# A change to a kernel

A Trainium2 kernel in raw Bass. Each change is traced through the code before it is run; then its result is given, and at the end why.

## The inputs

From the reference program:

~~~python
D_MODEL = 1024
BATCH = 1
SEQ = 1024
DEPTH = 1
DEC_BATCH = 1
DEC_SEQ = 64
PAST_LEN = 1024
CHUNK = 64
N_META = 16
HEAD_DIM = 64
A_HEADS = D_MODEL // HEAD_DIM
A_KV_HEADS = A_HEADS // 8
WINDOW = 128
WIN_CHUNKS = WINDOW // CHUNK
B_HEADS = D_MODEL // HEAD_DIM
B_KV_HEADS = 1
IDX_HEADS = 8
IDX_DIM = 64
TOPK_MAX = 256
Q_BLOCK = 128
INDEX_SCALE = (IDX_HEADS * IDX_DIM) ** -0.5
D_FF = 4 * D_MODEL
META_SLOTS = 2 * A_KV_HEADS + 2 * B_KV_HEADS
SPLIT_SIZES = (A_HEADS * HEAD_DIM, A_KV_HEADS * HEAD_DIM, A_KV_HEADS * HEAD_DIM,
               B_HEADS * HEAD_DIM, B_KV_HEADS * HEAD_DIM, B_KV_HEADS * HEAD_DIM,
               IDX_HEADS * IDX_DIM, IDX_DIM, IDX_HEADS, D_MODEL, D_MODEL)
D_IN = (A_HEADS + 2 * A_KV_HEADS + B_HEADS + 2 * B_KV_HEADS) * HEAD_DIM + IDX_HEADS * IDX_DIM + IDX_DIM + IDX_HEADS + 2 * D_MODEL
EPS = 1e-6
kernel_name = "hybrid_swa_sink_dsa_stream_step"
_drawn_inputs = setup_inputs
def setup_inputs(seed: int = 0) -> dict:
    key = jax.random.key(seed)
    ks = jax.random.split(key, 20)
    f32 = jnp.float32
    win = min(WINDOW, PAST_LEN)
    nrm = lambda k, shape, sc=1.0: jax.random.normal(k, shape, f32) * sc
    gain = lambda k: 1.0 + 0.05 * jax.random.normal(k, (DEPTH, D_MODEL), f32)
    return {
        "x_prompt": nrm(ks[0], (BATCH, SEQ, D_MODEL)),
        "x_sample": nrm(ks[1], (DEC_BATCH, DEC_SEQ, D_MODEL)),
        "cache_k_a": nrm(ks[2], (DEPTH, DEC_BATCH, win, A_KV_HEADS, HEAD_DIM)),
        "cache_v_a": nrm(ks[3], (DEPTH, DEC_BATCH, win, A_KV_HEADS, HEAD_DIM)),
        "cache_k_b": nrm(ks[4], (DEPTH, DEC_BATCH, PAST_LEN, B_KV_HEADS, HEAD_DIM)),
        "cache_v_b": nrm(ks[5], (DEPTH, DEC_BATCH, PAST_LEN, B_KV_HEADS, HEAD_DIM)),
        "cache_ki_b": nrm(ks[6], (DEPTH, DEC_BATCH, PAST_LEN, IDX_DIM)),
        "cache_meta": nrm(ks[7], (DEPTH, DEC_BATCH, N_META, META_SLOTS, HEAD_DIM)),
        "meta_tokens": nrm(ks[8], (N_META, D_MODEL)),
        "g_pre_mix": gain(ks[9]),
        "w_in": nrm(ks[10], (DEPTH, D_MODEL, D_IN), D_MODEL ** -0.5),
        "attn_sinks": nrm(ks[11], (DEPTH, A_HEADS), 0.5),
        "w_o": nrm(ks[12], (DEPTH, D_MODEL, D_MODEL), D_MODEL ** -0.5),
        "g_post_mix": gain(ks[13]),
        "g_pre_mlp": gain(ks[14]),
        "w_up": nrm(ks[15], (DEPTH, D_MODEL, D_FF), D_MODEL ** -0.5),
        "w_down": nrm(ks[16], (DEPTH, D_FF, D_MODEL), D_FF ** -0.5),
        "g_post_mlp": gain(ks[17]),
    }
def setup_inputs(seed=0):
    import zlib
    import numpy as np
    out = dict(_drawn_inputs(seed))
    spreads = {}
    factors = {'attn_sinks': 6.13}
    for name, (base, spread) in spreads.items():
        noise = np.random.default_rng([zlib.crc32(name.encode()), seed]).standard_normal(out[name].shape)
        drawn = base * np.exp(spread * noise) if base else spread * noise
        out[name] = __import__('jax').numpy.asarray(drawn.astype(out[name].dtype))
    for name, factor in factors.items():
        out[name] = (out[name] * factor).astype(out[name].dtype)
    return out
~~~

## The kernel

This version passes the check below. Parts that the changes do not touch are left out, as marked.

~~~python
from contextlib import ExitStack
from dataclasses import dataclass
from itertools import count
from math import prod
import concourse.bass as bass
from concourse import mybir
F32 = mybir.dt.float32
F32R = mybir.dt.float32r
ALU = mybir.AluOpType
ACT = mybir.ActivationFunctionType
P = 128
D = 1024
KT = D // P
HD = 64
HEADS = 16
PAIRS = HEADS // 2
CHUNK = 64
N_PROMPT, N_SAMPLE, N_META = 1024, 64, 16
N_QUERY = N_PROMPT + N_SAMPLE
N_TOK = N_QUERY + N_META
TILES = 9
SAMPLE_TILE = 8
PAST = 1024
WINDOW = 128
IDX_HEADS = 8
# ... lines 26 to 28 left out
RAW, STAGE, BANKS, SCORES = 4, 3, 4, 4
# ... lines 30 to 37 left out
UNSEEN = -3.0e38
def slope(h):
    return 2.0 ** (-8.0 * (h + 1) / HEADS)
def tile_rows(t):
    return P if t < SAMPLE_TILE else N_SAMPLE
# ... lines 43 to 65 left out
X_IN = 4
def unit_cols(ch):
    return sum(n for _, n in CHUNKS[ch][1])
# ... lines 69 to 81 left out
def input_norm(nc, top, c, b2, ws, ps, w_in, x_prompt, x_sample, meta_tokens, g_pre_mix, t_scr):
    xT_hi, xT_lo, w_raw, w_hi, w_lo, stage, w_idx = (b2[n] for n in ("xT_hi", "xT_lo", "w_raw", "w_hi", "w_lo", "stage", "w_idx"))
    group_done, group_out, wi_copied, stored = (ws[n] for n in ("group_done", "group_out", "wi_copied", "stored"))
    with ExitStack() as ctx:
# ... lines 86 to 111 left out
        with nc.Block() as block:
            @block.sync
            def _(sp):
                def load_x(t):
                    if t >= X_IN:
                        sp.wait_ge(normed, t - X_IN + 1)
                    dst = x_in[:, t % X_IN, :]
                    if t < SAMPLE_TILE:
                        sp.dma_start(dst, x_prompt[0, t * P:(t + 1) * P, :]).then_inc(x_loaded[t % X_IN], 16)
                    else:
                        sp.dma_start(dst[0:N_SAMPLE], x_sample[0]).then_inc(x_loaded[t % X_IN], 16)
                        sp.dma_start(dst[N_SAMPLE:N_SAMPLE + N_META], meta_tokens).then_inc(x_loaded[t % X_IN], 16)
# ... lines 124 to 142 left out
            def _(pool):
# ... lines 144 to 158 left out
            def _(act):
# ... lines 160 to 203 left out
            def _(dve):
                for f in range(KT):
                    for half in range(2):
                        rows = slice(half * HD, (half + 1) * HD)
                        dve.memset(c["q_scale"][rows, f:f + 1], HD ** -0.5 / slope(2 * f + half))
                        dve.memset(c["neg_slope"][rows, f:f + 1], -slope(2 * f + half))
                def split_lo(t):
                    for g in range(2):
# ... lines 212 to 214 left out
                        dst = (slice(None), slice(4 * g, 4 * g + 4), toks(t))
                        dve.tensor_tensor(xT_lo[dst], src, xT_hi[dst].bitcast(F32), ALU.subtract).then_inc(lo_done, 1)
# ... lines 217 to 237 left out
            def _(pe):
# ... lines 239 to 250 left out
                def group(t):
# ... lines 252 to 255 left out
                    for k in range(KT):
# ... lines 257 to 260 left out
                        for j, (a, b) in enumerate(((x_hi, wh), (x_hi, wl), (x_lo, wh))):
# ... lines 262 to 287 left out
def keys_seen(t):
    return P * (t + 1) if t < SAMPLE_TILE else PAST + N_SAMPLE
# ... lines 290 to 295 left out
GROUP_BASE = [sum(len(groups_of(i)) for i in range(c)) for c in range(len(CHUNKS) + 1)]
BLOCKS = N_PROMPT // CHUNK + 1
SAMPLE_BLOCK = BLOCKS - 1
BAND = 3 * CHUNK
BAND_ORDER = [("meta", 0, 1, 2), (0, 1, "meta", 2), (0, "meta", 1, 2)]
# ... lines 301 to 306 stand in the diff
        for spec in specs:
            if isinstance(spec, int):
                if spec > used:
                    ctx.enter_context(nc.sbuf_tensor(f"left_out{next(PLACED)}", [P, (spec - used) // 4], F32))
# ... lines 311 to 320 left out
W_RAW_AT = FOOT + X_BYTES + 4 * HALF
Q_RAW_AT = W_RAW_AT + 4 * RAW * 512
def projection_layout(nc):
    first = [("kp", [P, 2, N_PROMPT], F32R), ("ks", [P, 2, N_QUERY], F32R), ("rel", [P, 2, N_QUERY], F32),
             ("stage", [P, STAGE, 512], F32), ("w_idx", [P, TILES, IDX_HEADS], F32)]
    out = place(nc, *first, FOOT, ("xT_hi", [P, KT, N_TOK], F32R), ("xT_lo", [P, KT, N_TOK], F32R), ("w", [P, 4, KT, 512], F32R),
                ("w_raw", [P, RAW, 512], F32), ("q_raw", [P, IDX_HEADS, P], F32), ("q_st", [P, IDX_HEADS, P], F32R),
                ("dist", [P, N_PROMPT + P], F32), ("top8", [P, 2, 8], F32), ("score", [P, SCORES, N_META + N_QUERY], F32))
# ... lines 329 to 335 left out
KEYS = [("k_a_p", [P, 2, 2, KEYS_A]), ("k_b_p", [P, 2, N_META + N_PROMPT]), ("k_a_s", [P, 2, 2, N_META + BAND]),
        ("k_b_s", [P, 2, N_META + N_QUERY])]
def unrounded_keys(nc):
    return place(nc, KEYS_FROM, *[(n + "_fp32", shape, F32) for n, shape in KEYS])
def attention_layout(nc):
    return place(nc, ("q_st_first", [P, 2, HEADS, CHUNK], F32R), ("v_a_p", [P, SAMPLE_BLOCK, 2, 2 * COL], F32),
                 ("v_a_s", [P, 2, 2 * COL], F32), ("v_b_p", [P, 9, COL], F32), ("v_b_s", [P, 9, COL], F32),
                 FOOT, ("wo_raw", [P, KT, D], F32), ("pt", [P, PT, 9, P], F32), ("probs", [P, 3, N_META + N_QUERY], F32),
# ... lines 344 to 350 stand in the diff
    cache_k_a, cache_v_a, cache_k_b, cache_v_b, cache_meta = caches
    GROUPS = key_groups(kv, raw)
    sem = lambda n: top.enter_context(nc.semaphore(n))
    xT_hi, xT_lo, w_raw, w_hi, w_lo, stage, w_idx, kp, ks, rel, q_raw, q_st, score, top8, dist = (
        b2[n] for n in ("xT_hi", "xT_lo", "w_raw", "w_hi", "w_lo", "stage", "w_idx", "kp", "ks", "rel", "q_raw", "q_st",
                        "score", "top8", "dist"))
# ... lines 357 to 361 left out
    q_loaded, q_hi_done, q_lo_done = sem("p2_q_loaded"), sem("p2_q_hi_done"), sem("p2_q_lo_done")
# ... lines 363 to 374 left out
    q_first, q_first_hi = sem("p3_q_first"), sem("p3_q_first_hi")
    FIRST_QUERIES = split_places(kv["q_st_first"], kv["q_raw3"][:, 0], 2)
    VALUES_AT = 6
    REVERSED_AT = 512
    KEY_COLS = [slice(T_KA, T_KA + HD), slice(T_KA + HD, T_KA + 2 * HD), slice(T_KB, T_KB + HD)]
    A_GROUPS = sum(not group.sample and group.a for group in GROUPS)
    PROMPT_GROUPS = sum(not group.sample for group in GROUPS)
# ... lines 382 to 386 left out
    def work_place(i):
        at = REVERSED_AT if by_removal(i) else N_META
        return score[:tile_rows(INDEX_TILES[i]), mask_slot(i + 2), at:at + keys_seen(INDEX_TILES[i])]
# ... lines 390 to 396 left out
    K_GROUPS = [(0, 4, P, kp, 0), (4, 4, P, kp, 512), (8, 4, P, ks, 0), (12, 4, P, ks, 512), (16, 1, N_SAMPLE, ks, PAST)]
    with nc.Block() as block:
        @block.sync
        def _(sp):
            def store(ch, g):
# ... lines 402 to 410 left out
                else:
                    row = QT_ROW[segs[0][0]] + f * P
                    sp.dma_start(q_scr[row:row + P, t0:t0 + n], src[:, 0:n]).then_inc(stored[u % STAGE], 16)
# ... lines 414 to 416 left out
            def load_q(i):
                t = INDEX_TILES[i]
                r = tile_rows(t)
                src = q_scr[2048:2560, t * P:t * P + r].rearrange("(h d) n -> d h n", d=HD)
                for half in range(2):
                    sp.dma_start(q_raw[half * HD:(half + 1) * HD, :, 0:r], src).then_inc(q_loaded, 16)
            def store_mask(n, t):
                sp.wait_ge(mask_ready, n + 1)
                w = N_META + keys_seen(t)
                sp.dma_start(dist_scr[t, 0:tile_rows(t), 0:w], score[:tile_rows(t), mask_slot(n), 0:w])\
                  .then_inc(mask_stored[mask_slot(n)], 16)
            sp.dma_start(kv["sinks"][:], attn_sinks[0:1, :].to_broadcast([P, HEADS])).then_inc(sinks_loaded, 16)
            all_stored(0)
            for half in range(2):
# ... lines 431 to 434 left out
                sp.dma_start(k_raw[0:N_SAMPLE, 16, half, :],
                             t_scr[N_PROMPT:N_QUERY, T_KI:T_KI + HD]).then_inc(k_loaded, 16)
# ... lines 437 to 439 left out
            def load_prompt_keys():
                for i, cols in enumerate(KEY_COLS):
                    src = t_scr[0:N_PROMPT, cols].rearrange("(j p) d -> p j d", p=P)
                    for half in range(2):
                        sp.dma_start(raw["raw_p"][:, :, i, half], src).then_inc(prompt_loaded, 16)
# ... lines 445 to 454 stand in the diff
            for ch in range(1, N_CH):
                if ch == LAST:
                    sp.wait_ge(added, IDX_HEADS * len(INDEX_TILES))
# ... lines 458 to 482 left out
        def _(act):
# ... lines 484 to 492 left out
            def evacuate(ch, g):
# ... lines 494 to 499 left out
                dst = stage[:, u % STAGE, :]
                bank = ps[:, u % BANKS, :]
                if kind == GATE:
                    by_half = dst[:n, :].rearrange("p (h b d) -> p b h d", h=2, d=HD)
                    act.activation(by_half, bank[:n, :].rearrange("p (b h d) -> p b h d", h=2, d=HD), ACT.Sigmoid).then_inc(group_out, 1)
                elif segs[0][0] == QI:
                    act.activation(dst[:, 0:n], bank[:, 0:n], ACT.Copy).then_inc(group_out, 1)
                else:
                    pair = (QT_ROW[segs[0][0]] % D) // P + f
                    act.activation(dst[:, 0:n], bank[:, 0:n], ACT.Copy,
                                   scale=c["q_scale"][:, pair:pair + 1]).then_inc(group_out, 1)
            def keys_hi(j):
                _, tiles, n, dst, col = K_GROUPS[j]
                act.wait_ge(k_turned, j + 1)
                act.activation(dst[:, 0, col:col + tiles * n], ps[:, 4 + j % 2, 0:tiles * n], ACT.Copy).then_inc(k_hi_done, 1)
# ... lines 515 to 521 left out
            def load_sample_keys():
                act.wait_ge(added, IDX_HEADS * len(INDEX_TILES))
                for i, cols in enumerate(KEY_COLS):
                    src = t_scr[N_PROMPT:N_QUERY, cols]
                    act.dma_start(raw["raw_n"][:, i], src.unsqueeze(1).to_broadcast([N_SAMPLE, 2, HD])).then_inc(sample_loaded, 16)
                    src = cache_meta[0, 0, :, (0, 1, 4)[i], :]
                    act.dma_start(raw["raw_cm"][:, i], src.unsqueeze(1).to_broadcast([N_META, 2, HD])).then_inc(sample_loaded, 16)
                for half in range(2):
                    act.dma_start(raw["raw_ca"][:, :, half], cache_k_a[0, 0]).then_inc(sample_loaded, 16)
# ... lines 531 to 537 stand in the diff
            def queries_hi(i):
                r = tile_rows(INDEX_TILES[i])
                act.wait_ge(q_loaded, 32 * (i + 1))
                if i >= 1:
                    act.wait_ge(idx_done, IDX_HEADS * i)
                act.activation(q_st[:, :, 0:r], q_raw[:, :, 0:r], ACT.Copy).then_inc(q_hi_done, 1)
# ... lines 544 to 582 left out
        def _(pool):
# ... lines 584 to 594 left out
            def queries_lo(i):
# ... lines 596 to 600 left out
                pool.tensor_tensor(q_st[HD:, :, 0:r], q_raw[HD:, :, 0:r], q_st[HD:, :, 0:r].bitcast(F32),
# ... lines 602 to 624 left out
            pool.iota(dist[:], pattern=[[-1, N_PROMPT + P]], base=N_PROMPT, channel_multiplier=1,
# ... lines 626 to 661 left out
            st, loaded = FIRST_QUERIES(slice(HD, P))
            pool.tensor_tensor(st, loaded, st.bitcast(F32), ALU.subtract)
        @block.vector
        def _(dve):
            dve.wait_ge(dist_iota, 1)
            dve.scalar_tensor_tensor(out=dist[:], in0=dist[:], scalar=-1.0, in1=dist[:], op0=ALU.mult,
# ... lines 668 to 670 left out
            for half in range(2):
                rows = slice(half * HD, (half + 1) * HD)
                first = N_PROMPT - 2 * CHUNK + half * HD
                for kind in range(3):
                    at = 0
                    for part in BAND_ORDER[kind]:
                        if part == "meta":
                            dve.memset(kv["near_a"][rows, kind, at:at + N_META], 0.0)
# ... lines 679 to 688 left out
            for t in range(2):
                n = keys_seen(t)
                dve.tensor_copy(score[:, mask_slot(t), N_META:N_META + n], dist[:, N_PROMPT - t * P:N_PROMPT - t * P + n]).then_inc(mask_ready, 1)
            for j, (_, tiles, n, dst, col) in enumerate(K_GROUPS):
                dve.wait_ge(k_hi_done, j + 1)
                dve.tensor_tensor(dst[:, 1, col:col + tiles * n], ps[:, 4 + j % 2, 0:tiles * n],
                                  dst[:, 0, col:col + tiles * n].bitcast(F32), ALU.subtract).then_inc(k_lo_done, 1)
            steps = [0, 0]
            def ready(i):
# ... lines 698 to 711 left out
                if t < SAMPLE_TILE:
                    if by_removal(i):
                        dve.memset(score[0:CHUNK, slot, REVERSED_AT:REVERSED_AT + CHUNK], -UNSEEN).then_inc(select_step[i % 2], 1)
                    else:
                        dve.memset(score[0:CHUNK, slot, N_META + n - CHUNK:N_META + n], UNSEEN).then_inc(select_step[i % 2], 1)
                    steps[i % 2] += 1
                return work
            def finish(i, work):
# ... lines 720 to 730 left out
                dve.tensor_tensor(mask, mask, dist[:r, c0:c0 + n], ALU.min).then_inc(mask_ready, 1)
            rounds = [(keys_seen(t) - TOPK if by_removal(i) else TOPK) // 8 for i, t in enumerate(INDEX_TILES)]
# ... lines 733 to 736 left out
            for at in range(max(f + n for f, n in zip(first, rounds))):
                live = [i for i in range(len(INDEX_TILES)) if first[i] <= at < first[i] + rounds[i]]
                for i in live:
                    if at == first[i]:
# ... lines 741 to 751 left out
                for i in live:
                    if at == first[i] + rounds[i] - 1:
                        finish(i, works[i])
        @block.tensor
        def _(pe):
            def group(ch, g):
# ... lines 758 to 762 left out
                for k in range(KT):
# ... lines 764 to 771 left out
                    for j, (a, b) in enumerate(terms):
                        last = pe.matmul(out, a, b, start=(k == 0 and j == 0), stop=(k == KT - 1 and j == 2))
                last.then_inc(group_done, 1)
            def turn_keys(j):
                first, tiles, n, _, _ = K_GROUPS[j]
# ... lines 777 to 796 left out
            def index_scores(i, h):
# ... lines 798 to 806 left out
                keys = kp if t < SAMPLE_TILE else ks
# ... lines 808 to 828 left out
def band_kind(b):
    if b == 0:
        return 1, 2 * CHUNK
    if b == 1:
        return 2, CHUNK
    return (0, 0) if b == SAMPLE_BLOCK else ((b - 2) % 3, 0)
def band_start(b):
    if b < 2:
# ... lines 837 to 846 stand in the diff
KV_COPIES = 13
@dataclass
class KeyGroup:
    sample: bool
# ... lines 851 to 856 left out
    places: list
    def copies(self, ps, j):
        out = []
        for a, n, times, col, step in self.places:
# ... lines 861 to 864 left out
            dst = [k[:, part, col:col + times * step].rearrange("p (r c) -> p r c", c=step)[:, :, 0:n]
                   for part, k in enumerate((self.k, self.fp32))]
# ... lines 867 to 870 left out
            out.append((*dst, src))
        return out
def key_groups(kv, raw):
    out = []
    for g in range(2):
# ... lines 876 to 878 left out
        for j in range(0, 6, 3):
            out.append(KeyGroup(False, True, raw["raw_p"][:, j:j + 3, g], 3, P, *k,
                                [(0, BAND, 2, j // 3 * 2 * PERIOD + N_META, PERIOD)]))
        out.append(KeyGroup(False, True, raw["raw_p"][:, 6:8, g], 2, P, *k,
                            [(0, BAND, 1, 4 * PERIOD + N_META, 0), (BAND, CHUNK, 1, 5 * PERIOD + N_META, 0)]))
# ... lines 884 to 887 left out
    for g in range(3):
        k = [kv[n][:, g] if g < 2 else kv[n][:] for n in (("k_a_s", "k_a_s_fp32") if g < 2 else ("k_b_s", "k_b_s_fp32"))]
        old = raw["raw_ca"][:, g:g + 1] if g < 2 else raw["raw_cb"][:]
        past = WINDOW if g < 2 else PAST
        out.append(KeyGroup(True, g < 2, raw["raw_cm"][:, g:g + 1], 1, N_META, *k, [(0, N_META, 1, 0, 0)]))
        for j in range(0, past // P, 4):
            n = min(4, past // P - j)
            out.append(KeyGroup(True, g < 2, old[:, j:j + n], n, P, *k, [(0, n * P, 1, N_META + j * P, 0)]))
        out.append(KeyGroup(True, g < 2, raw["raw_n"][:, g:g + 1], 1, N_SAMPLE, *k, [(0, N_SAMPLE, 1, N_META + past, 0)]))
    return out
VALUES = slice(1, 1 + 2 * HD)
# ... lines 899 to 904 left out
def split_places(st, loaded, blocks):
    return lambda rows: (st[rows, 0:blocks].rearrange("p e h n -> p h e n"),
                         loaded[rows, :, 0:blocks * CHUNK].rearrange("p h (e n) -> p h e n", n=CHUNK))
def banded_values(kv, t_scr):
    va, out = kv["v_a_p"], []
    cols_a, meta = slice(T_VA, T_VA + 2 * HD), slice(N_QUERY, N_TOK)
    def window(blocks, col, n, token, done):
        first, count = blocks
        while n:
# ... lines 914 to 917 left out
            else:
                src = t_scr[token:token + BAND * count, cols_a].rearrange("(i r) d -> r i d", r=BAND)
# ... lines 920 to 923 left out
        src = t_scr[meta, cols_a].unsqueeze(1).to_broadcast([N_META, count, 2 * HD])
        out.append((va[row:row + N_META, first:first + 3 * count - 2:3, tile, VALUES], src))
    for blocks in ((2, 5), (3, 5), (4, 4), (0, 1), (1, 1)):
        b = blocks[0]
        kind, skip = band_kind(b)
        at, token = 0, max(b - 2, 0) * CHUNK
        run, done = 0, 0
        for part in BAND_ORDER[kind] + (None,):
            if part not in ("meta", None):
                if at >= skip:
                    run += CHUNK
                at += CHUNK
                continue
            if run:
                window(blocks, at - run - skip, run, token, done)
                done, run = done + run, 0
            if part == "meta":
                meta_values(blocks, at - skip)
                at += N_META
    return out
def value_loads(kv, t_scr, cache_v_a, cache_v_b, cache_meta):
    vs, vb, vbs = kv["v_a_s"], kv["v_b_p"], kv["v_b_s"]
    heads = lambda a: a.rearrange("n g d -> n (g d)")
    cols_a, cols_b = slice(T_VA, T_VA + 2 * HD), slice(T_VB, T_VB + HD)
    meta, new = slice(N_QUERY, N_TOK), slice(N_PROMPT, N_QUERY)
    first = P - N_META
    old = cache_v_a[0, 0]
    prompt, out = [], []
    out.append((vs[0:N_META, 0, VALUES], heads(cache_meta[0, 0, :, 2:4, :])))
    out.append((vs[N_META:P, 0, VALUES], heads(old[0:first])))
    out.append((vs[0:N_META, 1, VALUES], heads(old[first:WINDOW])))
    out.append((vs[N_META:N_META + N_SAMPLE, 1, VALUES], t_scr[new, cols_a]))
    for to, v, m, src, n in ((prompt, vb, t_scr[meta, cols_b], t_scr[0:N_PROMPT, cols_b], N_PROMPT),
                             (out, vbs, cache_meta[0, 0, :, 5, :], cache_v_b[0, 0, :, 0, :], PAST)):
        to.append((v[0:N_META, 0, 0:HD], m))
        to.append((v[N_META:P, 0, 0:HD], src[0:first]))
        to.append((v[:, 1:8, 0:HD], src[first:first + 7 * P].rearrange("(j p) d -> p j d", p=P)))
# ... lines 961 to 977 stand in the diff
        SAMPLE_FROM = min(u for u in range(UNITS) if SECTIONS[ALL[u][0]][0] == SAMPLE_TILE)
        STEPS = UNITS + 4
        q_raw, q_st, probs, pt, dist_b, neg, neg_part, inv, mixed, gates, merged, wo_raw = (
            kv[n] for n in ("q_raw3", "q_st3", "probs", "pt", "dist_b", "neg", "neg_part", "inv", "mixed", "gates", "merged", "wo_raw"))
# ... lines 982 to 988 left out
        q_loaded = [sem("p3_q_loaded0"), sem("p3_q_loaded1")]
        mask_stored = kv["mask_stored"]
        q_hi_done, q_lo_done = sem("p3_q_hi_done"), sem("p3_q_lo_done")
        dist_loaded = [sem("p3_dist_loaded0"), sem("p3_dist_loaded1")]
# ... lines 993 to 999 left out
        def unit(u):
            s, e, p = ALL[u]
            t, branch = SECTIONS[s]
# ... lines 1003 to 1009 stand in the diff
            n = len(tiles_of(u))
            return [(a, min(4, n - a)) for a in range(0, n, 4)]
        GROUPS = [0]
        for u in range(UNITS):
            GROUPS.append(GROUPS[-1] + len(groups(u)))
        BY_DVE = []
        for u in range(UNITS):
            n = len(groups(u))
            BY_DVE += [n == 1 and u % 2 == 1 or n == 3 and j == 2 or n == 2 and j == 1 and u % 2 == 1 for j in range(n)]
        dve_copies = lambda x: sum(BY_DVE[:x])
        act_copies = lambda x: x - dve_copies(x)
        def score_chunks(u):
            w = key_columns(unit(u)[1], block_of(u))
# ... lines 1023 to 1026 left out
        for u in range(UNITS):
            CHUNK_BASE.append(CHUNK_BASE[-1] + len(score_chunks(u)))
        def keys(u):
            _, branch, _, p = unit(u)
            b = block_of(u)
            if branch == 1:
                return (kv["k_b_p"] if b < SAMPLE_BLOCK else kv["k_b_s"])[:], 0
            g = p // 4
            return (kv["k_a_p"][:, g], band_start(b)) if b < SAMPLE_BLOCK else (kv["k_a_s"][:, g], 0)
        def values(u, j, rows):
            _, branch, _, p = unit(u)
            b = block_of(u)
            if branch == 1:
                return (kv["v_b_p"] if b < SAMPLE_BLOCK else kv["v_b_s"])[0:rows, j, :]
            cols = slice(p // 4 * COL, p // 4 * COL + COL)
            return kv["v_a_p"][0:rows, b, j, cols] if b < SAMPLE_BLOCK else kv["v_a_s"][0:rows, j, cols]
        def sum_column(q):
            _, branch, _, p = unit(q * QUAD)
            return 0 if branch == 0 and p // 4 == 0 else HD
        def queries(rows, s):
            t, branch = SECTIONS[s]
            return split_places(q_st[:, branch], q_raw[:, s % 2], halves(t))(rows)
# ... lines 1049 to 1056 stand in the diff
            last_quad[block_index[t, e], branch] = u // QUAD
        with nc.Block() as block:
            @block.sync
# ... lines 1060 to 1080 stand in the diff
                    for half in range(2):
                        dst = gates[half * HD:(half + 1) * HD, i % 2].rearrange("p a n -> p (a n)")
                        sp.dma_start(dst, gate_scr[half, rows_of(i), :]).then_inc(gates_loaded[i % 2], 16)
                def store_merged(i):
# ... lines 1085 to 1088 left out
                for n in range(MASKS - SCORES, MASKS):
                    t = INDEX_TILES[n - 2]
                    w = N_META + keys_seen(t)
                    sp.dma_start(dist_scr[t, 0:tile_rows(t), 0:w], kv["score"][:tile_rows(t), mask_slot(n), 0:w])\
                      .then_inc(mask_stored[mask_slot(n)], 16)
                for dst, src in B_VALUES:
                    sp.dma_start(dst, src).then_inc(b_values_loaded, 16)
# ... lines 1096 to 1103 left out
                for dst, src in SAMPLE_VALUES:
                    sp.dma_start(dst, src).then_inc(s_values_loaded, 16)
                copy = lambda dst, src: sp.dma_start(dst, src).then_inc(kv["stored"], 16)
                tail = slice(N_PROMPT - WINDOW, N_PROMPT)
# ... lines 1108 to 1113 left out
                copy(flat(outs["meta_prompt"]), t_scr[N_QUERY:N_TOK, 0:T_KI])
                copy(outs["k_a_sample"][0, 0, 0:WINDOW - N_SAMPLE], caches[0][0, 0, N_SAMPLE:WINDOW])
                copy(outs["v_a_sample"][0, 0, 0:WINDOW - N_SAMPLE], caches[1][0, 0, N_SAMPLE:WINDOW])
                copy(flat(outs["k_a_sample"])[WINDOW - N_SAMPLE:], t_scr[N_PROMPT:N_QUERY, T_KA:T_KA + 2 * HD])
                copy(flat(outs["v_a_sample"])[WINDOW - N_SAMPLE:], t_scr[N_PROMPT:N_QUERY, T_VA:T_VA + 2 * HD])
                copy(flat(outs["k_b_sample"]), t_scr[N_PROMPT:N_QUERY, T_KB:T_KB + HD])
                copy(flat(outs["v_b_sample"]), t_scr[N_PROMPT:N_QUERY, T_VB:T_VB + HD])
                copy(outs["ki_b_sample"][0, 0], t_scr[N_PROMPT:N_QUERY, T_KI:T_KI + HD])
                for s in range(len(SECTIONS)):
                    j, branch = divmod(s, 2)
# ... lines 1124 to 1130 stand in the diff
                            for i in (2 * j - 2, 2 * j - 1):
                                store_merged(i)
                            for i in mine:
                                load_gates(i)
# ... lines 1135 to 1139 left out
                for i in (BLOCKS - 2, BLOCKS - 1):
                    sp.wait_ge(merged_stored[i % 2], 32 * (i // 2 + 1))
                sp.wait_ge(kv["stored"], 16 * KV_COPIES)
                sp.wait_ge(wo_loaded, 32 * KT)
# ... lines 1144 to 1150 stand in the diff
                    pool.tensor_copy(st, loaded).then_inc(q_hi_done, 1)
                    pool.wait_ge(q_hi_done, s)
                    st, loaded = queries(slice(HD, P), s)
                    pool.tensor_tensor(st, loaded, st.bitcast(F32), ALU.subtract).then_inc(q_lo_done, 1)
# ... lines 1155 to 1168 left out
                for n, (dst, value) in enumerate(LATE_SETS):
                    if n:
                        pool.wait_ge(late_rows_set, n)
                    pool.memset(dst, value).then_inc(late_rows_set, 1)
                pool.wait_ge(late_rows_set, len(LATE_SETS))
                for s in range(len(SECTIONS)):
                    j, branch = divmod(s, 2)
                    if s + 1 < len(SECTIONS):
                        split_queries(s + 1)
                    if branch == 0 and j >= 1:
# ... lines 1179 to 1185 stand in the diff
                def copy_out(u):
                    for j, (a, n) in enumerate(groups(u)):
                        x = GROUPS[u] + j
                        if BY_DVE[x]:
# ... lines 1190 to 1195 left out
                def exp(u):
                    _, branch, e, p = unit(u)
                    w, h = key_columns(branch, block_of(u)) + (branch == 0), e * PAIRS + p
                    act.wait_ge(topped, CHUNK_BASE[u + 1])
                    act.activation(probs[:, u % 3, 0:w], probs[:, u % 3, 0:w], ACT.Exp, bias=neg[:, branch, h:h + 1],
                                   scale=-1.0).then_inc(exped, 1)
                for u in range(STEPS):
                    if u >= 2 and u - 2 < UNITS:
                        copy_out(u - 2)
                    if u < UNITS:
                        exp(u)
            @block.vector
            def _(dve):
                def subtract_distance(u):
                    t, branch, e, p = unit(u)
                    b = block_of(u)
                    i, h = block_index[t, e], e * PAIRS + p
                    if branch == 1 and p == 0:
                        dve.wait_ge(dist_loaded[i % 2], 32 * (i // 2 + 1))
# ... lines 1215 to 1221 stand in the diff
                        w = key_columns(branch, b)
                        dve.tensor_copy(probs[:, u % 3, w:w + 1], start)
                    chunks = score_chunks(u)
                    for j, (c0, c1) in enumerate(chunks):
# ... lines 1226 to 1230 left out
                        least = neg[:, branch, h:h + 1] if j == len(chunks) - 1 else neg_part[:, u % 2, j:j + 1]
                        dve.tensor_tensor_reduce(probs[:, u % 3, c0:c1], ps[:, x % 3, 0:c1 - c0], dist[:, c0:c1],
                                                 c["neg_slope"][:, p:p + 1], start, ALU.add, ALU.min, least).then_inc(topped, 1)
                def copy_out(u):
                    for j, (a, n) in enumerate(groups(u)):
# ... lines 1236 to 1243 left out
                def normalise(q):
                    t, branch, e, p = unit(q * QUAD)
                    i = block_index[t, e]
                    dve.wait_ge(valued, q * QUAD + QUAD)
                    at = sum_column(q)
                    dve.reciprocal(inv[:, q % 2].unsqueeze(2), out_bank(q)[:, :, at:at + 1]).then_inc(inv_ready, 1)
                    dve.wait_ge(inv_ready, q + 1)
                    if i >= 2:
                        dve.wait_ge(gated_a if branch == 0 else merged_done, i - 1)
                    out = mixed[:, branch, i % 2, p * HD:(p + QUAD) * HD].rearrange("p (a d) -> p a d", d=HD)
                    scale = inv[:, q % 2].unsqueeze(2).to_broadcast([P, QUAD, HD])
                    first = 1 if at == 0 else 0
                    dve.tensor_tensor(out, out_bank(q)[:, :, first:first + HD], scale, ALU.mult).then_inc(normed, 1)
                for u in range(STEPS):
                    if u < UNITS:
                        subtract_distance(u)
                    if u >= 7 and u % QUAD == 3 and u - 7 < UNITS:
                        normalise((u - 7) // QUAD)
                    if u >= 2 and u - 2 < UNITS:
# ... lines 1263 to 1270 left out
            def _(pe):
                def score(u):
                    t, branch, e, p = unit(u)
                    s = ALL[u][0]
                    if u and ALL[u - 1][0] != s:
                        pe.wait_ge(q_lo_done, s)
                    k, k0 = keys(u)
                    split = kv["q_st_first"][:, e] if s == 0 else q_st[:, branch, e]
                    q = split[:, 2 * p:2 * p + 2, :].rearrange("p h n -> p (h n)")
                    for j, (c0, c1) in enumerate(score_chunks(u)):
# ... lines 1281 to 1287 left out
                def turn(u):
                    tiles = tiles_of(u)
                    pe.wait_ge(exped, u + 1)
                    for j, (a, n) in enumerate(groups(u)):
                        x = GROUPS[u] + j
                        if x >= 3:
                            old = x - 3
                            pe.wait_ge(copied_dve if BY_DVE[old] else copied_act, dve_copies(old + 1) if BY_DVE[old] else act_copies(old + 1))
# ... lines 1296 to 1300 left out
                def weigh_values(u):
                    tiles = tiles_of(u)
                    q, a = divmod(u, QUAD)
# ... lines 1304 to 1316 left out
                    for j, (_, rows) in enumerate(tiles):
# ... lines 1318 to 1321 left out
                for u in range(STEPS):
                    if u >= 2 and u - 2 < UNITS:
                        turn(u - 2)
                    if u + 1 < UNITS:
                        score(u + 1)
                    if u >= 3 and u - 3 < UNITS:
# ... lines 1328 to 1333 left out
def up_weights(ctx, top, nc, w_up):
    return {"raw": ctx.enter_context(nc.sbuf_tensor("up_raw", [P, UP_UNITS, 2, CH], F32)),
            "src": w_up[0].rearrange("(u k p) f -> u p k f", k=2, p=P),
            "loaded": [top.enter_context(nc.semaphore(f"p5_up_loaded{i}")) for i in range(UP_UNITS)]}
def output_mix(nc, top, c, x2T, ps, weights, wo_raw, up, merged_scr, x_prompt, x_sample, g_post_mix, g_pre_mlp, x1_scr):
    x2T_hi, x2T_lo = x2T
    UNITS = 2 * KT
    POOL_UNITS = [n for n in range(UNITS) if n % 3 == 2]
    with ExitStack() as ctx:
# ... lines 1343 to 1368 left out
        def unit(n):
            return slice(None), n // 2, slice(512 * (n % 2), 512 * (n % 2) + 512)
# ... lines 1371 to 1374 left out
        with nc.Block() as block:
            @block.sync
            def _(sp):
# ... lines 1378 to 1407 left out
            def _(pool):
# ... lines 1409 to 1413 left out
            def _(act):
# ... lines 1415 to 1430 left out
                for n in range(UNITS):
                    act.activation(w_hi[unit(n)], wo_raw[unit(n)], ACT.Copy).then_inc(w_hi_done, 1)
# ... lines 1433 to 1446 left out
            def _(dve):
# ... lines 1448 to 1456 left out
                def merged_lo(t):
                    for g in range(2):
                        dve.wait_ge(m_hi_done, 2 * t + g + 1)
                        at = (slice(None), t % 2, slice(4 * g, 4 * g + 4), slice(0, tile_rows(t)))
                        dve.tensor_tensor(mT_lo[at], four(g, t), mT_hi[at].bitcast(F32), ALU.subtract).then_inc(m_lo_done, 1)
                def normed_lo(t):
                    for g in range(2):
                        dve.wait_ge(x_hi_done, 2 * t + g + 1)
                        at = (slice(None), slice(4 * g, 4 * g + 4), toks(t))
                        dve.tensor_tensor(x2T_lo[at], four(2 + g, t), x2T_hi[at].bitcast(F32), ALU.subtract).then_inc(x_lo_done, 1)
# ... lines 1467 to 1502 left out
            def _(pe):
# ... lines 1504 to 1523 left out
                def multiply(t):
# ... lines 1525 to 1528 left out
                    for k in range(KT):
                        m_hi, m_lo = mT_hi[:, t % 2, k, 0:r], mT_lo[:, t % 2, k, 0:r]
                        for half in range(2):
                            if t == 0:
                                n = 2 * k + half
                                pe.wait_ge(w_lo_dve, sum(m not in POOL_UNITS for m in range(n + 1)))
                                if n >= POOL_UNITS[0]:
                                    pe.wait_ge(w_lo_pool, sum(m in POOL_UNITS for m in range(n + 1)))
# ... lines 1537 to 1549 left out
def mlp(nc, top, c, x2T, ps, weights, up, w_down, g_post_mlp, x1_scr, y_prompt, y_sample):
# ... lines 1551 to 1559 left out
    with ExitStack() as ctx:
# ... lines 1561 to 1588 left out
        with nc.Block() as block:
            def store_y(sp, t):
                r = tile_rows(t)
                sp.wait_ge(y_ready, t + 1)
                dst = y_prompt[0, toks(t), :] if t < SAMPLE_TILE else y_sample[0]
                sp.dma_start(dst, total[:r, t, :]).then_inc(y_stored, 16)
            @block.sync
            def _(sp):
# ... lines 1597 to 1626 left out
            def _(pool):
# ... lines 1628 to 1632 left out
                def split_down_lo(j):
                    for u in range(DOWN_UNITS):
                        f, half = divmod(u, 2)
                        at = (slice(None), f, slice(512 * half, 512 * half + 512))
                        pool.wait_ge(down_hi_done, j * DOWN_UNITS + (u + 1))
                        pool.tensor_tensor(down_lo[at], down_raw[:, u, :], down_hi[at].bitcast(F32), ALU.subtract).then_inc(down_lo_done, 1)
# ... lines 1639 to 1651 left out
            def _(act):
# ... lines 1653 to 1691 left out
            def _(dve):
# ... lines 1693 to 1745 left out
            def _(pe):
# ... lines 1747 to 1780 left out
def streaming_step(nc, a, o):
    scratch = lambda name, shape: nc.dram_tensor(name, shape, F32).ap()
    t_scr = scratch("t_scr", (N_TOK, T_WIDTH))
    q_scr = scratch("q_scr", (2 * D + IDX_HEADS * HD, N_QUERY))
    gate_scr = scratch("gate_scr", (2, N_QUERY, D))
    dist_scr = scratch("dist_scr", (TILES, P, N_META + N_QUERY))
# ... lines 1787 to 1797 left out
        kv = attention_layout(nc) | {"score": b2["score"]} | unrounded_keys(nc) | near | attention_signals(top, nc)
# ... lines 1799 to 1831 left out
~~~

## The check

Each version is built for the chip and then run in the instruction-level simulator with its race detector on. The run must end, and the outputs must be finite and agree with the reference within bounds. A version can fail by a data race, a semaphore race, a deadlock, NaN or inf, wrong values, a read of memory that it has not written, or a refusal by the build. The simulator fills memory that was never written with NaN and refuses most reads of bytes that still belong to an earlier tile.

## Change 1, to the kernel above

~~~diff
--- before.py
+++ after.py
@@ -301,6 +301,18 @@
 PERIOD = N_META + BAND
 KEYS_A = N_PROMPT + N_META * -(-N_PROMPT // BAND)
 COL = HD + 1
+def key_columns(branch, b):
+    if branch == 1:
+        return N_META + (N_QUERY if b == SAMPLE_BLOCK else CHUNK * (b + 1))
+    return N_META + min(BAND, CHUNK * (b + 1))
+LOADS_FIRST = 4
+def block_in_pair(j, e):
+    if j == SAMPLE_TILE:
+        return SAMPLE_BLOCK
+    return j if e else SAMPLE_BLOCK - 1 - j
+def dist_place(j, e):
+    return key_columns(1, block_in_pair(j, 0)) if e else 0
+PAIR_DIST = dist_place(0, 1) + N_META + CHUNK
 def place(nc, *specs):
     out, used = {}, 0
     with ExitStack() as ctx:
@@ -344,7 +356,7 @@
                  ("merged", [P, 2, D // 2], F32),
                  FOOT + X_BYTES, ("gates", [P, 2, 2, D // 2], F32), ("mixed", [P, 2, 2, D // 2], F32),
                  ("q_st3", [P, 2, 2, HEADS, CHUNK], F32R), KEYS_FROM, *[(n, shape, F32R) for n, shape in KEYS],
-                 Q_RAW_AT, ("q_raw3", [P, 2, HEADS, P], F32), ("dist_b", [P, 2, N_META + N_QUERY], F32),
+                 Q_RAW_AT, ("q_raw3", [P, 2, HEADS, P], F32), ("dist_b", [P, 2, PAIR_DIST], F32),
                  ("neg", [P, 2, 2 * PAIRS], F32), ("neg_part", [P, 2, 2], F32), ("inv", [P, 2, QUAD], F32))
 def projection(nc, top, c, b2, ws, kv, raw, ps, w_in, caches, cache_ki_b, attn_sinks, t_scr, q_scr, gate_scr, dist_scr):
     N_CH = len(CHUNKS)
@@ -445,10 +457,11 @@
                     src = t_scr[N_QUERY:N_TOK, cols]
                     sp.dma_start(raw["raw_m"][:, i], src.unsqueeze(1).to_broadcast([N_META, 2, HD])).then_inc(prompt_loaded, 16)
             def load_first_queries():
-                t = ATTENTION_ORDER[0]
-                src = q_scr[0:D, t * P:(t + 1) * P].rearrange("(h d) n -> d h n", d=HD)
-                for half in range(2):
-                    sp.dma_start(kv["q_raw3"][half * HD:(half + 1) * HD, 0], src).then_inc(q_first, 16)
+                for e in range(2):
+                    at = block_in_pair(0, e) * CHUNK
+                    src = q_scr[0:D, at:at + CHUNK].rearrange("(h d) n -> d h n", d=HD)
+                    for half in range(2):
+                        sp.dma_start(kv["q_raw3"][half * HD:(half + 1) * HD, 0, :, e * CHUNK:(e + 1) * CHUNK], src).then_inc(q_first, 16)
             def load_values(part):
                 for dst, src in A_VALUES[part::2]:
                     sp.dma_start(dst, src).then_inc(values_loaded, 16)
@@ -531,7 +544,7 @@
                     act.dma_start(raw["raw_cb"][:, :, half], cache_k_b[0, 0, :, 0, :].rearrange("(j p) d -> p j d", p=P))\
                        .then_inc(sample_loaded, 16)
             def first_queries_hi():
-                act.wait_ge(q_first, 32)
+                act.wait_ge(q_first, 16 * LOADS_FIRST)
                 act.wait_ge(kt_turned, PROMPT_GROUPS)
                 st, loaded = FIRST_QUERIES(slice(0, P))
                 act.activation(st, loaded, ACT.Copy).then_inc(q_first_hi, 1)
@@ -837,10 +850,6 @@
         return 0
     first = b - 2
     return first * CHUNK + N_META * (first // 3 + (first % 3 > 0))
-def key_columns(branch, b):
-    if branch == 1:
-        return N_META + (N_QUERY if b == SAMPLE_BLOCK else CHUNK * (b + 1))
-    return N_META + min(BAND, CHUNK * (b + 1))
 def key_tiles(branch, b):
     w = key_columns(branch, b) + (branch == 0)
     return [(i, min(P, w - i)) for i in range(0, w, P)]
@@ -961,17 +970,16 @@
         to.append((v[0:N_META, 8, 0:HD], src[first + 7 * P:n]))
     out.append((vbs[N_META:N_META + N_SAMPLE, 8, 0:HD], t_scr[new, cols_b]))
     return prompt, out
-ATTENTION_ORDER = list(range(SAMPLE_TILE - 1, -1, -1)) + [SAMPLE_TILE]
 PT, QUAD = 4, 4
 def attention(nc, top, c, ps, kv, wo_loaded, w_o, q_scr, gate_scr, dist_scr, merged_scr, t_scr, caches, outs):
     with ExitStack() as ctx:
         sem = lambda n: top.enter_context(nc.semaphore(n))
-        ORDER = ATTENTION_ORDER
-        SECTIONS = [(t, branch) for t in ORDER for branch in range(2)]
+        SECTIONS = [(t, branch) for t in range(TILES) for branch in range(2)]
         halves = lambda t: 2 if t < SAMPLE_TILE else 1
-        BLOCK_ORDER = [(t, e) for t in ORDER for e in range(halves(t))]
+        BLOCK_ORDER = [(t, e) for t in range(TILES) for e in range(halves(t))]
         block_index = {at: i for i, at in enumerate(BLOCK_ORDER)}
-        ALL = [(s, e, p) for s, (t, _) in enumerate(SECTIONS) for e in range(halves(t)) for p in range(PAIRS)]
+        ALL = [(s, e, p) for s, (t, _) in enumerate(SECTIONS) for q in range(PAIRS // QUAD) for e in range(halves(t))
+               for p in range(QUAD * q, QUAD * q + QUAD)]
         UNITS = len(ALL)
         QUADS = UNITS // QUAD
         SECTION_END = [max(u for u in range(UNITS) if ALL[u][0] == s) + 1 for s in range(len(SECTIONS))]
@@ -1003,7 +1011,7 @@
             return t, branch, e, p
         def block_of(u):
             t, _, e, _ = unit(u)
-            return 2 * t + e
+            return block_in_pair(t, e)
         def tiles_of(u):
             return key_tiles(unit(u)[1], block_of(u))
         def groups(u):
@@ -1049,8 +1057,8 @@
         def out_bank(q):
             return ps[:, O_BANK + q % 2, 0:QUAD * COL].rearrange("p (a d) -> p a d", d=COL)
         def rows_of(i):
-            t, e = BLOCK_ORDER[i]
-            return slice((2 * t + e) * CHUNK, (2 * t + e + 1) * CHUNK)
+            b = block_in_pair(*BLOCK_ORDER[i])
+            return slice(b * CHUNK, (b + 1) * CHUNK)
         last_quad = {}
         for u in range(UNITS):
             t, branch, e, _ = unit(u)
@@ -1060,21 +1068,24 @@
             def _(sp):
                 def load_q(s):
                     t, branch = SECTIONS[s]
-                    r = tile_rows(t)
                     if s >= 3:
                         sp.wait_ge(q_lo_done, s - 2)
-                    src = q_scr[branch * D:(branch + 1) * D, t * P:t * P + r].rearrange("(h d) n -> d h n", d=HD)
-                    for half in range(2):
-                        sp.dma_start(q_raw[half * HD:(half + 1) * HD, s % 2, :, 0:r], src).then_inc(q_loaded[s % 2], 16)
+                    for e in range(halves(t)):
+                        at = block_in_pair(t, e) * CHUNK
+                        src = q_scr[branch * D:(branch + 1) * D, at:at + CHUNK].rearrange("(h d) n -> d h n", d=HD)
+                        for half in range(2):
+                            dst = q_raw[half * HD:(half + 1) * HD, s % 2, :, e * CHUNK:(e + 1) * CHUNK]
+                            sp.dma_start(dst, src).then_inc(q_loaded[s % 2], 16)
                 def load_dist(i):
                     t, e = BLOCK_ORDER[i]
-                    if i >= 2:
-                        old = max(u for u in range(UNITS) if unit(u)[1] == 1 and block_index[unit(u)[0], unit(u)[2]] == i - 2)
+                    if t >= 2:
+                        old = max(u for u in range(UNITS) if unit(u)[0:2] == (t - 2, 1))
                         sp.wait_ge(topped, CHUNK_BASE[old + 1])
-                    w = key_columns(1, 2 * t + e)
+                    b = block_in_pair(t, e)
+                    w, at = key_columns(1, b), dist_place(t, e)
                     for half in range(2):
-                        sp.dma_start(dist_b[half * HD:(half + 1) * HD, i % 2, 0:w], dist_scr[t, e * CHUNK:(e + 1) * CHUNK, 0:w])\
-                          .then_inc(dist_loaded[i % 2], 16)
+                        sp.dma_start(dist_b[half * HD:(half + 1) * HD, t % 2, at:at + w],
+                                     dist_scr[b // 2, b % 2 * CHUNK:b % 2 * CHUNK + CHUNK, 0:w]).then_inc(dist_loaded[i % 2], 16)
                 def load_gates(i):
                     if i >= 2:
                         sp.wait_ge(merged_done, i - 1)
@@ -1124,7 +1135,7 @@
                     if s + 2 < len(SECTIONS):
                         load_q(s + 2)
                     if branch == 0:
-                        mine = [i for i, (t, _) in enumerate(BLOCK_ORDER) if t == ORDER[j]]
+                        mine = [i for i, (t, _) in enumerate(BLOCK_ORDER) if t == j]
                         if j >= 1:
                             for i in mine:
                                 load_dist(i)
@@ -1144,7 +1155,7 @@
             @block.gpsimd
             def _(pool):
                 def split_queries(s):
-                    pool.wait_ge(q_loaded[s % 2], 32 * (s // 2 + s % 2))
+                    pool.wait_ge(q_loaded[s % 2], sum(32 * halves(SECTIONS[r][0]) for r in range(1, s + 1) if r % 2 == s % 2))
                     if s >= 2:
                         pool.wait_ge(scored, CHUNK_BASE[SECTION_END[s - 2]])
                     st, loaded = queries(slice(0, P), s)
@@ -1179,7 +1190,7 @@
                         gate_b(2 * j - 2)
                         gate_b(2 * j - 1)
                     if branch == 1:
-                        for e in range(halves(ORDER[j])):
+                        for e in range(halves(j)):
                             gate_a(2 * j + e)
             @block.scalar
             def _(act):
@@ -1215,7 +1226,7 @@
                     if u >= 3:
                         dve.wait_ge(turned, GROUPS[u - 2])
                     if branch == 1:
-                        dist, start = dist_b[:, i % 2, :], -UNSEEN
+                        dist, start = dist_b[:, t % 2, dist_place(t, e):], -UNSEEN
                     else:
                         kind, skip = band_kind(b)
                         dist, start = kv["near_a"][:, kind, skip:], kv["neg_sinks"][:, p:p + 1]
~~~

### Trace

**Step 1. The hunks in order.**
- Constants: `key_columns` moves up. `LOADS_FIRST`, `block_in_pair`, `dist_place` and `PAIR_DIST` are new.
- Layout: `dist_b` goes from [P, 2, 1104] to [P, 2, PAIR_DIST].
- `load_first_queries`: four DMAs on `q_first` instead of two.
- `first_queries_hi`: waits for 16 * LOADS_FIRST.
- The old `key_columns` is deleted.
- `ATTENTION_ORDER` is deleted. SECTIONS, BLOCK_ORDER and ALL use pair indices, and quads alternate over e.
- `block_of` and `rows_of` go through `block_in_pair`.
- `load_q`: one pair of DMAs per half on `q_loaded[s % 2]`.
- `load_dist`: buffer slot `t % 2`, offset `dist_place`, a new guard, semaphore still `dist_loaded[i % 2]`.
- `mine` and the gate loops use j directly.
- `split_queries`: new wait sum.
- `subtract_distance`: reads slot `t % 2` at `dist_place(t, e)`.

**Step 2. Names and block mapping.** BLOCKS = 17 and SAMPLE_BLOCK = 16. Pair 0 is blocks 15 and 0, pair 3 is 12 and 3, pair 7 is 8 and 7, and j = 8 gives 16. Each block occurs once. `key_columns` needs N_META, N_QUERY, CHUNK, SAMPLE_BLOCK and BAND, all defined above it, and PAIR_DIST is evaluated after its functions. This closes.

**Step 3. Width of `dist_b`.** dist_place(0, 1) = 16 + 64 * 16 = 1040, so PAIR_DIST = 1040 + 80 = 1120. For pair j the first part is 16 + 64(16 - j) and the second 16 + 64(j + 1), summing to 1120 for every j. The sample needs 16 + 1088 = 1104. No part overlaps or overruns. The growth is 128 bytes per partition; the address Q_RAW_AT itself cannot be formed from the printed lines.

**Step 4. First queries.** Two e values times two halves write columns 0:64 and 64:128 of `q_raw3[:, 0]`, giving 64 increments. The wait is 16 * 4 = 64. `FIRST_QUERIES` splits 128 columns into e = 0 and e = 1, which matches `kv["q_st_first"][:, e]`. The counts agree.

**Step 5. `q_loaded`.** Do old and new loads share a semaphore while a wait is open? load_q(1) gives 64, and split_queries(1) waits for 64. load_q(3) waits for `q_lo_done` >= 1, so split 1 has consumed its count before the next increments. Split 3 waits for 128. On parity 0, r starts at 2: split 2 waits for 64, split 4 for 128, and split 16 for 7 * 64 + 32 = 480, which is what the loads give with one half in the sample. Each generation is consumed before the next on that parity is issued, through `sp.wait_ge(q_lo_done, s - 2)`.

**Step 6. Unit order.** A paired section runs e=0 p 0..3, e=1 p 0..3, e=0 p 4..7, e=1 p 4..7, so each aligned quad has one e. `normalise` takes e and p from `q * QUAD`, so its destination is right. `last_quad` keeps the last assignment, so e = 0 finishes in the third quad. `mixed` is indexed by i % 2, equal to e for pairs, and is guarded by `gated_a` or `merged_done` at i - 1, signals of the previous pair. `gate_a(2 * j + e)` is called in e order, as are the last quads. No cyclic wait appears in the printed lines; the bodies of `gate_a` and `gate_b` are left out.

**Step 7. `load_dist`, data slots.** The slot is `t % 2`. For t >= 2, `old` is the last unit of section (t - 2, 1), and `sp.wait_ge(topped, CHUNK_BASE[old + 1])` waits for all readers of that slot, including p 4..7 of both halves. Overwriting is therefore guarded. For t = 0 and 1 the two slots are fresh.

**Step 8. `load_dist`, semaphore.** The increments still go to `dist_loaded[i % 2]`, with i = 2t + e, so the index is e and not t % 2. The reader does `dve.wait_ge(dist_loaded[i % 2], 32 * (i // 2 + 1))`: for e = 0, 32 at t=0, 64 at t=1, 96 at t=2. Can pair t + 1's increments arrive before DVE's wait for pair t?

Before the change, load i >= 2 waited for the readers of i - 2, and those readers had passed their wait. One generation per semaphore was in flight. Now load_dist(2) has t = 1 and no wait of its own.

At s = 2, SP first runs load_q(4), which waits for `q_lo_done` >= 2. Split 2 waits for `scored` up to SECTION_END[0], the end of (0, branch 0). DVE's wait for 32 is at the first unit of section 1, later in DVE order. Nothing here orders that wait before load_dist(2). `store_merged(0)` comes after `load_dist` in the same iteration, so it does not help. The first load of pair 0 is in left-out lines, so whether its completion is waited for there is not shown. A middle trip needs no such line.

**Step 9. Middle trip, t = 2 at s = 4.** load_q(6) waits for `q_lo_done` >= 4, that is, section 2 = (1, branch 0) scored. load_dist(4) then waits for `topped` through section 1 = (0, branch 1). DVE's wait `dist_loaded[0] >= 64`, for pair 1, belongs to section 3, which neither condition reaches.

So load_dist(2), two DMAs worth 32, and load_dist(4), two more worth 32, may both be outstanding on `dist_loaded[0]` when the wait for 64 is open. After pair 0's 32, any 32 of those 64 increments meet it. `store_merged(0)` and `store_merged(1)`, issued at s = 2, concern pair 0 only, and the loads of gates follow `merged_done` of pair 0; none proves load_dist(2) landed.

Both are SP DMAs. The Trainium skill's DMA page says completion is not FIFO per issuing engine, and that two DMAs in flight sharing one semaphore let a wait pass before the earlier one has landed. Issue order does not rescue it. The same holds for `dist_loaded[1]`.

**Step 10. Last trip.** load_dist(16), the sample, uses `dist_loaded[0]`, slot 0, and waits for section (6, 1). DVE's wait for pair 7, 256 on that semaphore, is still ahead. It is the same fault.

**Step 11. Remaining places.** `gates_loaded[i % 2]` keeps its guard `merged_done` at i - 1, one generation at a time. `rows_of` maps gate rows by block. `dist_scr[b // 2, ...]` reads tiles 7 and 0 for pair 0; the mask waits ahead of it are in left-out lines. `neg` slots by h are reused only a section pair later. The value waits on PE are also left out.

**Step 12. Weighing.** Addresses, widths and counts hold. The buffer became double by pair while the semaphore stayed double by half, so two generations of increments can meet one DVE wait. That is present in the ordering on every trip from pair 1 on, whatever the timing. Stale `dist_b` reads would be only a consequence on some schedules. The forecast is a semaphore race on `dist_loaded`.

Verdict before the run: it fails with a semaphore race (chance of passing: 14 in 100).

### Result

The version failed with a semaphore race.

~~~text
SemaphoreRace: SP (I-6486) increments semaphore 168:p3_dist_loaded0 from 64 to 80 and is not ordered after DVE (I-8520)'s wait for it >= 64, which can be met by SP (I-6457) (incremented it to 48), SP (I-6458) (incremented it to 64) and also by SP (I-6458) (incremented it to 64) and this update: on hardware the wait may pass after either.
~~~

## Trying a fix

Steps 8 and 9 found this. I-6457 and I-6458 raise `p3_dist_loaded0` to 48 and 64 for pair 1; I-6486 is pair 2's first load, to 80, unordered with I-8520's wait for 64. The semaphore must follow the slot, `t % 2`, whose guard already orders reuse.

~~~diff
--- before.py
+++ after.py
@@ -1086,5 +1086,5 @@
                     for half in range(2):
                         sp.dma_start(dist_b[half * HD:(half + 1) * HD, t % 2, at:at + w],
-                                     dist_scr[b // 2, b % 2 * CHUNK:b % 2 * CHUNK + CHUNK, 0:w]).then_inc(dist_loaded[i % 2], 16)
+                                     dist_scr[b // 2, b % 2 * CHUNK:b % 2 * CHUNK + CHUNK, 0:w]).then_inc(dist_loaded[t % 2], 16)
                 def load_gates(i):
                     if i >= 2:
@@ -1223,5 +1223,5 @@
                     i, h = block_index[t, e], e * PAIRS + p
                     if branch == 1 and p == 0:
-                        dve.wait_ge(dist_loaded[i % 2], 32 * (i // 2 + 1))
+                        dve.wait_ge(dist_loaded[t % 2], 32 * sum(halves(r) for r in range(t % 2, t + 1, 2)))
                     if u >= 3:
                         dve.wait_ge(turned, GROUPS[u - 2])
~~~

Each wait now counts every load of its slot so far: 64 per pair, 288 at the sample. Loads for t follow `topped` of pair t - 2, hence both of its waits. Half 0 now also waits for half 1's load, which `mine` issues under the same guard, so no cycle appears. No semaphore is added. The remaining risk is left-out lines that issue the first loads, or a second fault hidden behind this one. Chance of passing: 83 in 100.

The patched version passed the check.

The run reports no race on `p3_dist_loaded0` or `p3_dist_loaded1` in the simulator; it was not run on a chip. The patch cures the fault: `topped` for pair t - 2 lies behind both waits on that slot. One semaphore for each slot and half would stand behind the same guard, and half 0 would then not wait for half 1's load (not run). The wait at `e == 1` repeats the same count, and no other printed place needs mending.

## Why change 1 failed

An increment that a wait does not count is safe when it is ordered after that wait, or after the increments that the wait counted. This follows from how the check treats a wait for at least a count. Before the change, load i waited for the readers of i - 2, which stand behind the wait on the same semaphore.

After it, pair 2's load waits only for the readers of pair 0, so it is ordered neither after pair 1's wait for 64 nor after the increments which that wait counted.

On a chip. DVE could read `dist_b` before pair 1's data has landed (not run).

The trace in hindsight. The forecast was right. Step 9 decided it: load_dist(4) on `dist_loaded[0]`, the open wait for 64, and a guard that reaches only section (0, 1).

Step 12 is false in "on every trip from pair 1 on": pair 8 has no later load. The open waits are those of pairs 1 to 7 on `dist_loaded[0]` and 1 to 6 on `dist_loaded[1]`.

Step 8's doubt about pair 0's wait for 32 rested partly on left-out lines. Steps 3, 6 and 11 left the space total, gate bodies and mask waits open; the patched version keeps those parts and passes.

To carry over. When a change re-indexes a double buffer and its reuse guard, check that the guard still orders the reuse of the DMA semaphore; indexing both by the same key is one way. For each wait, ask whether the next load's increments are ordered after that wait or after the increments that it counts; ordered after neither, they race.
